# A change to a kernel

A Trainium2 kernel in raw Bass. Each change is traced through the code before it is run; then its result is given, and at the end why.

## The inputs

From the reference program:

~~~python
D_MODEL = 1024
BATCH = 1
SEQ = 1024
DEPTH = 2
A_HEADS = 8
A_HEAD_DIM = 64
A_WIDTH = A_HEADS * A_HEAD_DIM
IDX_HEADS = 8
IDX_DIM = 64
TOPK_MAX = 256
Q_BLOCK = 128
REL_BUCKETS = 32
REL_MAX_DIST = 128
B_HEADS = 4
B_KEY_DIM = 64
B_VAL_DIM = 128
B_KEY_WIDTH = B_HEADS * B_KEY_DIM
B_VAL_WIDTH = B_HEADS * B_VAL_DIM
GATE_RANK = 16
GATE_NORMALIZER = 16.0
GLA_CHUNK = 64
LRU_WIDTH = D_MODEL
LRU_BLOCKS = 4
LRU_BLOCK_DIM = LRU_WIDTH // LRU_BLOCKS
CONV_WIDTH = 4
LRU_C = 8.0
EPS = 1e-6
N_EVEN = (DEPTH + 1) // 2
N_ODD = DEPTH // 2
EVEN_SPLIT_SIZES = (
    A_WIDTH, A_WIDTH, A_WIDTH, A_WIDTH,
    IDX_HEADS * IDX_DIM, IDX_DIM, IDX_HEADS,
    B_KEY_WIDTH, B_KEY_WIDTH, B_VAL_WIDTH,
    B_VAL_WIDTH, GATE_RANK,
)
EVEN_IN = sum(EVEN_SPLIT_SIZES)
MIX_WIDTH_EVEN = A_WIDTH + B_VAL_WIDTH
kernel_name = "hybrid_dsa_gla_rglru_sandwich"
_drawn_inputs = setup_inputs
def setup_inputs(seed: int = 0) -> dict:
    key = jax.random.key(seed)
    ks = jax.random.split(key, 20)
    f32 = jnp.float32
    def nrm(k, shape, scale):
        return jax.random.normal(k, shape, f32) * scale
    u = jax.random.uniform(ks[16], (N_ODD, LRU_WIDTH), f32, 0.9, 0.999)
    a0 = u ** (1.0 / LRU_C)
    return {
        'x': nrm(ks[0], (BATCH, SEQ, D_MODEL), 1.0),
        'rel_bias': nrm(ks[1], (REL_BUCKETS, A_HEADS), 0.2),
        'pre_norm': 1.0 + nrm(ks[2], (DEPTH, D_MODEL), 0.05),
        'post_norm': 1.0 + nrm(ks[3], (DEPTH, D_MODEL), 0.05),
        'even_w_in': nrm(ks[4], (N_EVEN, D_MODEL, EVEN_IN), D_MODEL ** -0.5),
        'even_gate_w2': nrm(ks[5], (N_EVEN, GATE_RANK, B_KEY_WIDTH), GATE_RANK ** -0.5),
        'even_gate_b2': nrm(ks[6], (N_EVEN, B_KEY_WIDTH), 0.1),
        'even_w_out': nrm(ks[7], (N_EVEN, MIX_WIDTH_EVEN, D_MODEL), MIX_WIDTH_EVEN ** -0.5),
        'odd_w_in': nrm(ks[8], (N_ODD, D_MODEL, 2 * LRU_WIDTH), D_MODEL ** -0.5),
        'odd_conv_w': nrm(ks[9], (N_ODD, CONV_WIDTH, LRU_WIDTH), CONV_WIDTH ** -0.5),
        'odd_conv_b': nrm(ks[10], (N_ODD, LRU_WIDTH), 0.02),
        'odd_w_a': nrm(ks[11], (N_ODD, LRU_BLOCKS, LRU_BLOCK_DIM, LRU_BLOCK_DIM), LRU_BLOCK_DIM ** -0.5),
        'odd_b_a': nrm(ks[12], (N_ODD, LRU_WIDTH), 0.02),
        'odd_w_x': nrm(ks[13], (N_ODD, LRU_BLOCKS, LRU_BLOCK_DIM, LRU_BLOCK_DIM), LRU_BLOCK_DIM ** -0.5),
        'odd_b_x': nrm(ks[14], (N_ODD, LRU_WIDTH), 0.02),
        'odd_lambda': jnp.log(a0) - jnp.log1p(-a0),
        'odd_w_out': nrm(ks[15], (N_ODD, LRU_WIDTH, D_MODEL), LRU_WIDTH ** -0.5),
    }
def setup_inputs(seed=0):
    import zlib
    import numpy as np
    out = dict(_drawn_inputs(seed))
    spreads = {}
    factors = {'rel_bias': 3.087, 'odd_b_a': 22.387, 'odd_b_x': 8.0}
    for name, (base, spread) in spreads.items():
        noise = np.random.default_rng([zlib.crc32(name.encode()), seed]).standard_normal(out[name].shape)
        drawn = base * np.exp(spread * noise) if base else spread * noise
        out[name] = __import__('jax').numpy.asarray(drawn.astype(out[name].dtype))
    for name, factor in factors.items():
        out[name] = (out[name] * factor).astype(out[name].dtype)
    return out
~~~

## The kernel

This version passes the check below. Parts that the changes do not touch are left out, as marked.

~~~python
from contextlib import ExitStack, contextmanager
import numpy as np
import concourse.bass as bass
from concourse import mybir
F32 = mybir.dt.float32
F32R = mybir.dt.float32r
BF16 = mybir.dt.bfloat16
I32 = mybir.dt.int32
ALU = mybir.AluOpType
ACT = mybir.ActivationFunctionType
P = 128
T = 1024
D = 1024
NT = T // P
KD = D // P
HALF = 512
A_HEADS, A_DIM = 8, 64
PAIRS = A_HEADS // 2
TOPK = 256
B_HEADS, B_KEY, B_VAL = 4, 64, 128
CHUNK = 64
NCH = T // CHUNK
RANK = 16
BUCKETS, MAX_DIST = 32, 128
NEAR = 2 * P
LRU_BLOCKS = 4
EPS = 1e-6
LRU_C = 8.0
NEG = -3.0e38
AQ, AK, AV, AG = 0, 512, 1024, 1536
IQ, IK, BQ, BV, BG, BLR = 2048, 2560, 2632, 3144, 3656, 4168
IW_BLR_AT = 96
QBS = list(range(TOPK // P, NT))
GROUPS = ([2, 5, 7], [3, 4, 6])
COL = {qb: n for n, qb in enumerate(GROUPS[0] + GROUPS[1])}
BITS = 31
LOGIT_SCALE = (A_DIM ** -0.5, 1.0)
def pieces(w):
    return (1, w) if w <= HALF else (2, w // 2)
class Tally:
    def __init__(self, sem):
        self.sem, self.n = sem, 0
    def __call__(self, ins, by=1):
        ins.then_inc(self.sem, by)
        self.n = self.n + by
        return ins
@contextmanager
def rounds(eng, count, *per_round):
    bases = [t.n for t, _ in per_round]
    with eng.Fori(0, count) as i:
        for (t, step), base in zip(per_round, bases):
            t.n = base + i * step
        yield i
    for (t, step), base in zip(per_round, bases):
        t.n = base + count * step
def build(nc, x, rel_bias, pre_norm, post_norm, even_w_in, even_gate_w2, gate_b2, even_w_out,
          odd_w_in, odd_channels, odd_w_a, odd_w_x, odd_w_out, near_buckets, out):
    ctx = ExitStack()
    KB = 1024
    BASE = 16512
    R0, R1, R2, R3 = BASE, BASE + 64 * KB, BASE + 128 * KB, BASE + 168 * KB
    R4 = R3 + 39424
    def at(name, shape, dt, offset):
        return nc.alloc_sbuf_tensor_at(name, shape, dt, offset=offset)
    def dram(name, shape):
        return nc.dram_tensor(name, shape, F32).ap()
    def sem(name):
        return ctx.enter_context(nc.semaphore(name))
# ... lines 69 to 73 left out
    xc = at("xc", [P, 2, T], F32, R0 + 32 * KB)
    xcH = at("xcH", [P, 2, T], F32R, R0 + 40 * KB)
# ... lines 76 to 108 left out
    def score_of(qb):
        return score[:, sc_off[qb]:sc_off[qb] + (qb + 1) * P]
    def mask_of(qb):
        return mask[:, mk_off[qb]:mk_off[qb] + (qb + 1) * P]
# ... lines 113 to 117 left out
    SM = R1 + 40 * KB + 256
# ... lines 119 to 167 left out
    t_r = at("t_r", [P, T], F32, R3 + 12 * KB)
    t_i = at("t_i", [P, T], F32, R3 + 16 * KB)
    t_a = at("t_a", [P, T], F32, R3 + 20 * KB)
    t_t = at("t_t", [P, T], F32, R3 + 24 * KB)
    silu_g = at("silu_g", [P, 2, T], F32, R0 + 56 * KB)
    xr = at("xr", [P, T + 4], F32, R3 + 28 * KB)
# ... lines 174 to 189 left out
    conv_w = small[:, 68:100].rearrange("p (c j) -> p c j", j=4)
    conv_b, bias_a, bias_x = small[:, 100:108], small[:, 108:116], small[:, 116:124]
    lam, lam_e, lam_p, lam_n = (small[:, 124 + 8 * n:132 + 8 * n] for n in range(4))
    lam_z = small[:, 164:172]
    ps = ctx.enter_context(nc.psum_tensor("ps", [P, 8, HALF], F32))
# ... lines 195 to 200 left out
    def row(a):
        return bass.AP(tensor=a.tensor, offset=a.offset, ap=[[0, P], [1, D]])
    C_BQK, C_BV, C_AG, C_BG, C_AV, C_PAIR, C_WOE, C_ODD, C_WOO = 4, 8, 12, 16, 20, 24, 32, 40, 56
    def dst_slot(c):
        return c % 2 if C_PAIR <= c < C_WOE else c % 4
    Q_IQ, Q_MIX, Q_IW, Q_BQK, Q_BV, Q_AG, Q_BG, Q_GATE, Q_AV, Q_PAIR = 0, 8, 10, 11, 19, 35, 43, 51, 55, 71
    def used_up(c):
        if c < C_BQK:
            return 2 * c + 2
        if c < C_BV:
            return Q_BQK + 2 * (c - C_BQK) + 2
        if c < C_AG:
            return Q_BV + NT * ((c - C_BV) // 2 + 1)
        if c < C_AV:
            return Q_AG + 2 * (c - C_AG) + 2
        return Q_AV + NT * ((c - C_AV) // 2 + 1)
    small_in = sem("small_in")
    x_in = [sem("x_in0"), sem("x_in1")]
    raw_in = [sem("raw_in0"), sem("raw_in1")]
# ... lines 220 to 246 left out
    xr_ready, conv_done, xch_done, xcl_done = sem("xr_ready"), sem("conv_done"), sem("xch_done"), sem("xcl_done")
    odd_full, xr_pad, sgg_done, silu_g_done = sem("odd_full"), sem("xr_pad"), sem("sgg_done"), sem("silu_g_done")
    gate_full, gate_sig, decay_done, tanh_done, ratio_done, mult_done, y_done = (
        sem(n) for n in ("gate_full", "gate_sig", "decay_done", "tanh_done", "ratio_done", "mult_done", "y_done"))
# ... lines 251 to 253 left out
    S_BANK = [2, 4]
    def keys(qb):
        return max(NEAR, (qb + 1) * P)
    UNITS = [(e, qb) for e in range(2) for qb in range(NT)]
# ... lines 258 to 263 left out
    NU, NG = len(UNITS), len(TURNS)
    block = ctx.enter_context(nc.Block())
    @block.sync
    def _(sp):
        def load_raw(c):
            if c >= 2:
                sp.wait_ge(w_lo, c - 1)
            starts = {0: IQ, C_BQK: BQ, C_BV: BV, C_AG: AG, C_BG: BG, C_AV: AV}
            if c < C_PAIR:
                at_col = starts[c // 4 * 4] + c % 4 * P
                src = w_even[:, :, at_col:at_col + P]
            elif c < C_WOE:
                at_col = (AQ, AK)[c % 2] + (c - C_PAIR) // 2 * P
                src = w_even[:, :, at_col:at_col + P]
            elif c < C_ODD or c >= C_WOO:
                k = c - (C_WOE if c < C_ODD else C_WOO)
                w = even_w_out if c < C_ODD else odd_w_out
                sp.dma_start(raw_row[:, c % 2, :], w[0, k * P:(k + 1) * P, :]).then_inc(raw_in[c % 2], 16)
                return
            else:
                n, j = divmod(c - C_ODD, 4)
                at_col = j // 2 * D + (2 * n + j % 2) * P
                src = w_odd[:, :, at_col:at_col + P]
            sp.dma_start(raw[:, c % 2, :, :], src).then_inc(raw_in[c % 2], 16)
        def load_x(t):
            if t >= 2:
                sp.wait_ge(h_ready, t - 1)
            sp.dma_start(xt0[:, t % 2, :], x[0, t * P:(t + 1) * P, :]).then_inc(x_in[t % 2], 16)
# ... lines 292 to 317 left out
        for c in range(C_AG, C_AV):
            for hf in range(2):
                sp.wait_ge(proj_free, Q_AG + 2 * (c - C_AG) + hf + 1)
                sp.dma_start(gate_d[c - C_AG, :, hf * HALF:(hf + 1) * HALF], gst[:, hf, :]).then_inc(gate_out[hf], 16)
            if c + 3 < C_AV + 2:
                load_raw(c + 3)
# ... lines 324 to 331 left out
        for p in range(PAIRS):
# ... lines 333 to 340 left out
            for e in range(2):
# ... lines 342 to 344 left out
                for dst, half in ((qS[0:64, e, :], stH[src, 0, :]), (qS[64:P, e, :], stL[src, 0, :]),
                                  (kSH[0:64, e, :], stH[src, 1, :]), (kSH[64:P, e, :], stH[src, 1, :]),
                                  (kSL[0:64, e, :], stL[src, 1, :]), (kSL[64:P, e, :], stL[src, 1, :])):
                    sp.dma_start(dst.bitcast(F32), half.bitcast(F32)).then_inc(stacked[e], 16)
                if p:
                    sp.wait_ge(near_ready, NU * (p - 1) + NT * (e + 1))
# ... lines 351 to 373 left out
            if t >= 1 and t - 1 < NT:
                u = t - 1
                sp.wait_ge(x1_ready, u + 1)
                sp.dma_start(x1_d[u * P:(u + 1) * P, :], xt1[:, u % 2, :]).then_inc(x1_out[u % 2], 16)
        for e in range(2):
            sp.wait_ge(x1_out[e], 16 * NT // 2)
        sp.wait_ge(h1_ready, NT)
        def load_gates(n):
            for g, w in enumerate((odd_w_a, odd_w_x)):
                sp.dma_start(gw_raw[:, g, :, :], w[0, n].rearrange("(k p) e -> p k e", p=P)).then_inc(gw_in, 16)
        load_gates(0)
        for n in range(LRU_BLOCKS):
            for j in range(4):
                c = C_ODD + 4 * n + j + 2
                load_raw(c)
            if n + 1 < LRU_BLOCKS:
                sp.wait_ge(gw_lo, n + 1)
                load_gates(n + 1)
        sp.wait_ge(y_done, KD + 2)
        sp.dma_start(wpost[:, :], row(post_norm[1])).then_inc(row_in, 16)
        for t in range(2):
            sp.dma_start(xt2[:, t % 2, :], x1_d[t * P:(t + 1) * P, :]).then_inc(x2_in[t % 2], 16)
        for k in range(2, KD):
            load_raw(C_WOO + k)
        for t in range(NT):
            sp.wait_ge(x2_ready, t + 1)
            sp.dma_start(out[0, t * P:(t + 1) * P, :], tmp2[:, t % 2, :]).then_inc(o2_out[t % 2], 16)
            if t + 2 < NT:
                sp.dma_start(xt2[:, t % 2, :], x1_d[(t + 2) * P:(t + 3) * P, :]).then_inc(x2_in[t % 2], 16)
        for e in range(2):
            sp.wait_ge(o2_out[e], 16 * NT // 2)
    @block.gpsimd
    def _(pool):
        def low(c):
            pool.wait_ge(w_hi, c + 1)
            if C_WOE <= c < C_ODD or c >= C_WOO:
                k = c - (C_WOE if c < C_ODD else C_WOO)
                hi, lo = (woH, woL) if c < C_ODD else (w2oH, w2oL)
                pool.tensor_tensor(lo[:, k, :], raw_row[:, c % 2, :], hi[:, k, :].bitcast(F32), ALU.subtract).then_inc(w_lo, 1)
            else:
                s = dst_slot(c)
                pool.tensor_tensor(wL[:, s, :, :], raw[:, c % 2, :, :], wH[:, s, :, :].bitcast(F32), ALU.subtract).then_inc(w_lo, 1)
# ... lines 416 to 475 left out
        def low_pair(c, s):
            pool.wait_ge(w_hi, c + 1)
            pool.tensor_tensor(wL[:, s, :, :], raw[:, s, :, :], wH[:, s, :, :].bitcast(F32), ALU.subtract).then_inc(w_lo, 1)
        def near_bias(p, u):
            e, qb = UNITS[u]
            w = min(NEAR, (qb + 1) * P)
            if u % NT == 0:
                pool.wait_ge(near_in[e], 16 * p + 16)
            pool.wait_ge(s_masked, NU * p + u + 1)
            dst = mask_of(qb)[:, (qb + 1) * P - w:]
            pool.tensor_tensor(dst, nearm[:, qb, NEAR - w:NEAR], near[:, e, NEAR - w:NEAR], ALU.add).then_inc(near_ready, 1)
        with rounds(pool, PAIRS - 1) as p:
            for u in range(NU):
# ... lines 489 to 508 left out
        def low_odd(c, s):
            pool.wait_ge(w_hi, c + 1)
            pool.tensor_tensor(wL[:, s, :, :], raw[:, s % 2, :, :], wH[:, s, :, :].bitcast(F32), ALU.subtract).then_inc(w_lo, 1)
        def low_gates(n):
            pool.wait_ge(gw_hi, n + 1)
            pool.tensor_tensor(gwL[:, :, :, :], gw_raw[:, :, :, :], gwH[:, :, :, :].bitcast(F32), ALU.subtract).then_inc(gw_lo, 1)
        def odd_weights(n, last):
            low_odd(C_ODD + 4 * n + 2, 2)
            low_odd(C_ODD + 4 * n + 3, 3)
            low_gates(n)
            if not last:
                low_odd(C_ODD + 4 * n + 4, 0)
                low_odd(C_ODD + 4 * n + 5, 1)
# ... lines 522 to 533 left out
    def _(act):
        def high(c):
            act.wait_ge(raw_in[c % 2], 16 * (c // 2 + 1))
            if C_WOE <= c < C_ODD or c >= C_WOO:
                k = c - (C_WOE if c < C_ODD else C_WOO)
                if c < C_ODD:
                    act.wait_ge(proj_full, Q_PAIR + 4 * PAIRS)
                else:
                    act.wait_ge(odd_full, 5 + 8 * LRU_BLOCKS)
                act.activation((woH if c < C_ODD else w2oH)[:, k, :], raw_row[:, c % 2, :], ACT.Copy).then_inc(w_hi, 1)
                return
            if 4 <= c < C_PAIR + 2:
                act.wait_ge(proj_full, used_up(c - 4))
            act.activation(wH[:, dst_slot(c), :, :], raw[:, c % 2, :, :], ACT.Copy).then_inc(w_hi, 1)
        steps = Tally(act_step)
        def own(ins):
            steps(ins)
            act.wait_ge(act_step, steps.n)
        def square(t, tile, ss, junk):
            own(act.activation(junk[:, :], tile, ACT.Square, accum_out=ss[:, t:t + 1]))
        def root(t, ss, done):
            act.activation(rms[:, t:t + 1], ss[:, t:t + 1], ACT.Sqrt, bias=epst, scale=1.0 / D).then_inc(done, 1)
# ... lines 556 to 559 left out
        def norm0(t):
            act.wait_ge(x_in[t % 2], 16 * (t // 2 + 1))
            square(t, xt0[:, t % 2, :], ssq, junk0)
            root(t, ssq, rms_ready)
# ... lines 564 to 593 left out
        for hf in range(2):
# ... lines 595 to 650 left out
        for t in range(NT + 1):
            if t < NT:
                act.wait_ge(kn_full, t + 1)
                if t >= 2:
                    act.wait_ge(u_full, 2 * (t - 1))
                act.activation(kn[:, t % 2, :, :], ps[:, t % 2, 0:2 * P].rearrange("p (a n) -> p a n", a=2), ACT.Copy).then_inc(kn_ready, 1)
            if t:
                u = t - 1
# ... lines 659 to 663 left out
                for h in range(B_HEADS):
                    ins = act.activation(gjunk[:, h, :], ps[:, b, h * B_VAL:(h + 1) * B_VAL], ACT.Square,
                                         accum_out=gssq[:, u * B_HEADS + h:u * B_HEADS + h + 1])
                ins.then_inc(o_out, 1)
        act.wait_ge(o_out, NT)
        act.activation(grms, gssq, ACT.Sqrt, bias=epst, scale=1.0 / B_VAL).then_inc(o_out, 1)
        for s in range(2):
            high(C_AV + 2 * s + 2)
            high(C_AV + 2 * s + 3)
            for t in range(NT):
                q = Q_AV + NT * s + t
                act.wait_ge(proj_full, q + 1)
                act.activation(v[:, t, s * NEAR:(s + 1) * NEAR], ps[:, q % 2, 0:NEAR], ACT.Copy).then_inc(proj_free, 1)
        act.wait_ge(par_in, 16)
        own(act.activation(lam_e, lam, ACT.Abs))
        act.activation(lam_e, lam_e, ACT.Exp, scale=-1.0).then_inc(lam_1, 1)
        act.sem_inc(turn_out, 2)
        act.sem_inc(gate_sig, 1)
        def split_pair(f):
            j, hf = divmod(f, 2)
            act.activation(stH[:, j, hf * HALF:(hf + 1) * HALF], ps[:, 0, :], ACT.Copy, scale=LOGIT_SCALE[j]).then_inc(proj_high, 1)
        for f in range(4):
            act.wait_ge(proj_full, Q_PAIR + f + 1)
            split_pair(f)
        def high_pair(c, s, p):
            act.wait_ge(raw_in[s], 16 * (C_PAIR // 2 + p + 2))
            act.wait_ge(proj_full, Q_PAIR + 2 * (c - C_PAIR - 1))
            act.activation(wH[:, s, :, :], raw[:, s, :, :], ACT.Copy).then_inc(w_hi, 1)
        def attention(p, last):
            for u in range(NU + 1):
# ... lines 694 to 712 left out
                if u:
                    for g in per_unit[u - 1]:
                        first, m = TURNS[g]
                        act.wait_ge(turn_full, 3 + NG * p + g + 1)
                        act.wait_ge(pv_done, NG * p + g + 1)
                        act.activation(pT[:, g % 2, 0:m * P], ps[:, (1, 6)[g % 2], 0:m * P], ACT.Copy).then_inc(turn_out, 1)
        with rounds(act, PAIRS - 1) as p:
            attention(p, False)
        attention(PAIRS - 1, True)
        for k in range(KD):
            act.wait_ge(gt_in[k % 2], 16 * (k // 2 + 1))
            if k >= 2:
                act.wait_ge(mix_done, k - 1)
            act.activation(sg[:, k % 2, :], gt[:, k % 2, :], ACT.Sigmoid).then_inc(sig_done, 1)
        high(C_ODD)
        high(C_ODD + 1)
        act.wait_ge(mix_done, KD)
        def split_mix(t):
            if t >= 2:
                act.wait_ge(mix_full, t - 1)
            act.activation(msH[:, t % 2, :, :], mixT[:, :, t * P:(t + 1) * P], ACT.Copy).then_inc(ms_hi, 1)
        split_mix(0)
        split_mix(1)
        for t in range(NT + 1):
            if t < NT:
                b = S_BANK[t % 2]
                act.wait_ge(mix_full, t + 1)
                own(act.activation(junk2[:, :].rearrange("p (b w) -> p b w", b=2), ps[:, b:b + 2, :], ACT.Square, accum_out=ssq[:, t:t + 1]))
                root(t, ssq, post_rms)
                if t + 2 < NT:
                    split_mix(t + 2)
                act.wait_ge(x1_ready, t + 1)
                square(t, xt1[:, t % 2, :], ssq, junk2)
                root(t, ssq, rms1_ready)
            if t:
                u = t - 1
                act.wait_ge(h1_turned, u + 1)
                act.activation(h1H[:, :, u * P:(u + 1) * P], ps[:, 6:8, :].rearrange("p b (k n) -> p (b k) n", n=P),
                               ACT.Copy).then_inc(h1h_done, 1)
        act.wait_ge(xr_pad, 1)
        def high_odd(c, s, n):
            act.wait_ge(odd_full, 3 + 2 * (c - C_ODD - 2))
            act.activation(wH[:, s, :, :], raw[:, s % 2, :, :], ACT.Copy).then_inc(w_hi, 1)
        def odd_block(n, last):
            act.wait_ge(raw_in[0], 16 * (2 * n + C_ODD // 2 + 2))
            high_odd(C_ODD + 4 * n + 2, 2, n)
            act.wait_ge(raw_in[1], 16 * (2 * n + C_ODD // 2 + 2))
            high_odd(C_ODD + 4 * n + 3, 3, n)
            act.wait_ge(gw_in, 32 * n + 32)
            act.wait_ge(gate_full, 1 + 4 * n)
            act.activation(gwH[:, :, :, :], gw_raw[:, :, :, :], ACT.Copy).then_inc(gw_hi, 1)
            for j in range(2):
                for hf in range(2):
                    act.wait_ge(odd_full, 5 + 8 * n + 2 * j + hf + 1)
                    act.wait_ge(conv_done, 1 + 2 * n + j)
                    act.activation(xr[:, 3 + hf * HALF:3 + (hf + 1) * HALF], ps[:, hf, :], ACT.Copy).then_inc(xr_ready, 1)
                act.wait_ge(conv_done, 1 + 2 * n + j + 1)
                act.activation(xcH[:, j, :], xc[:, j, :], ACT.Copy).then_inc(xch_done, 1)
            if not last:
                act.wait_ge(raw_in[0], 16 * (2 * n + C_ODD // 2 + 3))
                high_odd(C_ODD + 4 * n + 4, 0, n)
            for j in range(2):
                act.wait_ge(y_done, 2 * n + j + 1)
                for hf in range(2):
                    act.wait_ge(odd_full, 5 + 8 * n + 4 + 2 * j + hf + 1)
                    act.activation(silu_g[:, j, hf * HALF:(hf + 1) * HALF], ps[:, hf, :], ACT.Sigmoid).then_inc(sgg_done, 1)
                if not last and j == 0:
                    act.wait_ge(raw_in[1], 16 * (2 * n + C_ODD // 2 + 3))
                    high_odd(C_ODD + 4 * n + 5, 1, n)
            for j in range(2):
                J = 2 * n + j
                act.wait_ge(y_done, J + 2)
                for g, dst, bias in ((0, t_r, bias_a), (1, t_i, bias_x)):
                    act.wait_ge(gate_full, 1 + 4 * n + 2 * j + g + 1)
                    b = S_BANK[g]
                    act.activation(dst[:, :].rearrange("p (b w) -> p b w", b=2), ps[:, b:b + 2, :], ACT.Sigmoid,
                                   bias=bias[:, bass.ds(J, 1)]).then_inc(gate_sig, 1)
                act.wait_ge(gate_sig, 1 + 4 * n + 2 * j + 1)
                act.activation(t_a[:, :], t_r[:, :], ACT.Exp, scale=lam_n[:, bass.ds(J, 1)]).then_inc(decay_done, 1)
                act.activation(t_t[:, :], t_r[:, :], ACT.Tanh, scale=lam_p[:, bass.ds(J, 1)]).then_inc(tanh_done, 1)
                act.wait_ge(ratio_done, J + 1)
                act.activation(t_r[:, :], t_t[:, :], ACT.Sqrt).then_inc(mult_done, 1)
        act.wait_ge(lam_3, 1)
        with rounds(act, LRU_BLOCKS - 1) as n:
            odd_block(n, False)
        odd_block(LRU_BLOCKS - 1, True)
        for k in range(KD):
            high(C_WOO + k)
        act.wait_ge(y_done, KD + 2)
        def split_y(t):
            if t >= 2:
                act.wait_ge(mix2_full, t - 1)
            act.activation(ysH[:, t % 2, :, :], y[:, :, t * P:(t + 1) * P], ACT.Copy).then_inc(ys_hi, 1)
        split_y(0)
        split_y(1)
        for t in range(NT):
            b = S_BANK[t % 2]
            act.wait_ge(mix2_full, t + 1)
            own(act.activation(junk3[:, :].rearrange("p (b w) -> p b w", b=2), ps[:, b:b + 2, :], ACT.Square, accum_out=ssq[:, t:t + 1]))
            root(t, ssq, post2_rms)
            if t + 2 < NT:
                split_y(t + 2)
    @block.vector
    def _(dve):
        steps = Tally(dve_step)
        def own(ins):
            steps(ins)
            dve.wait_ge(dve_step, steps.n)
        dve.sem_inc(s_masked, NT)
        dve.sem_inc(out_done, 1)
# ... lines 823 to 846 left out
        for hf in range(2):
# ... lines 848 to 855 left out
        for qb in QBS:
            w = (qb + 1) * P
            for h in range(A_HEADS):
                dve.wait_ge(relu_done, n + 1)
                if h == 0:
                    dve.tensor_scalar(score_of(qb), relu[:, n % 2, 0:w], wq[:, qb, h:h + 1], None, ALU.mult).then_inc(acc_done, 1)
                else:
                    dve.wait_ge(acc_done, n)
                    dve.scalar_tensor_tensor(score_of(qb), relu[:, n % 2, 0:w], wq[:, qb, h:h + 1], score_of(qb),
                                             ALU.mult, ALU.add).then_inc(acc_done, 1)
                n += 1
        dve.wait_ge(diag_done, len(QBS))
# ... lines 868 to 871 left out
        own(dve.tensor_copy(bit_i[:, 0:BITS - 1], bitf[:, 1:BITS]))
        def count(qb, threshold, op, dst):
            j = COL[qb]
            return steps(dve.tensor_scalar(junk1[:, j % 3, 0:(qb + 1) * P], score_of(qb), threshold, None, op, ALU.add,
                                           accum_out=dst[:, j:j + 1]))
        for g in range(2):
            for qb in GROUPS[g]:
                count(qb, 0.0, ALU.is_ge, cnt)
            dve.wait_ge(dve_step, steps.n)
        own(dve.tensor_scalar(rej[:, :], cnt[:, :], float(TOPK), -1.0, ALU.is_lt, ALU.mult))
        own(dve.tensor_scalar(cand[:, :], rej[:, :], 1 << 30, None, ALU.bitwise_xor))
        def settle(g, i, more):
            cols = slice(3 * g, 3 * g + 3)
            own(dve.tensor_scalar(rej[:, cols], cnt[:, cols], float(TOPK), bitf[:, i], ALU.is_lt, ALU.mult))
            if more:
                own(dve.scalar_tensor_tensor(cand[:, cols], cand[:, cols], bit_i[:, i], rej[:, cols],
                                             ALU.bitwise_xor, ALU.bitwise_xor))
            else:
                own(dve.tensor_tensor(cand[:, cols], cand[:, cols], rej[:, cols], ALU.bitwise_xor))
        for g in range(2):
            for qb in GROUPS[g]:
                count(qb, cand_f[:, COL[qb]:COL[qb] + 1], ALU.is_ge, cnt)
            dve.wait_ge(dve_step, steps.n)
        with rounds(dve, BITS - 1, (steps, 10)) as i:
            for g in range(2):
# ... lines 897 to 901 left out
        for g in range(2):
            for qb in GROUPS[g]:
                count(qb, cand_f[:, COL[qb]:COL[qb] + 1], ALU.is_gt, cnt)
            dve.wait_ge(dve_step, steps.n)
        own(dve.tensor_scalar(need[:, :], cnt[:, :], -1.0, float(TOPK), ALU.mult, ALU.add))
        for qb in QBS:
# ... lines 908 to 915 left out
        for hf in range(2):
# ... lines 917 to 932 left out
        for t in range(NT):
# ... lines 934 to 939 left out
            for c in (2 * t, 2 * t + 1):
# ... lines 941 to 947 left out
                for pr in range(2):
                    for e in range(2):
                        rows = slice(64 * e, 64 * e + 64)
                        ins = dve.scalar_tensor_tensor(state[rows, (c + 1) % 4, pr, :], state[rows, c % 4, pr, :],
                                                       decay[rows, pr, c:c + 1],
                                                       ps[rows, 6 + c % 2, pr * 2 * B_VAL + e * B_VAL:pr * 2 * B_VAL + (e + 1) * B_VAL],
                                                       ALU.mult, ALU.add)
                ins.then_inc(st_ready, 1)
        dve.wait_ge(o_out, NT + 1)
        dve.reciprocal(grstd, grms).then_inc(gla_norm, 1)
        dve.wait_ge(lam_1, 1)
        own(dve.tensor_scalar(lam_p, lam_e, 2.0, None, ALU.add))
# ... lines 960 to 969 left out
        own(dve.tensor_scalar(lam_n, lam_p, -LRU_C, None, ALU.mult))
        dve.tensor_scalar(lam_p, lam_p, LRU_C, None, ALU.mult).then_inc(lam_3, 1)
        def low_pair_result(f):
            j, hf = divmod(f, 2)
            cols = slice(hf * HALF, (hf + 1) * HALF)
            dve.scalar_tensor_tensor(stL[:, j, cols], ps[:, 0, :], LOGIT_SCALE[j], stH[:, j, cols].bitcast(F32),
                                     ALU.mult, ALU.subtract).then_inc(proj_free, 1)
# ... lines 977 to 980 left out
        def attention(p, last):
            for u in range(NU + 2):
                s = u % 2
                if u < NU:
# ... lines 985 to 998 left out
                    dve.wait_ge(s_masked, NT + NU * p + u + 1)
                    dve.tensor_scalar(nmx[:, s:s + 1], mx[:, s:s + 1], -1.0, None, ALU.mult).then_inc(max_ready, 1)
                if not last and u >= 5 and u % 4 == 1 and u // 4 - 1 < 4:
                    f = u // 4 - 1
# ... lines 1003 to 1008 left out
                if u >= 2:
# ... lines 1010 to 1012 left out
                    cols = a_nat[:, qb, :].rearrange("p (a e n) -> p a e n", e=2, n=A_DIM)[:, bass.ds(p, 1), e, :]
                    dve.tensor_scalar(cols, ps[:, 7:8, e * A_DIM:(e + 1) * A_DIM], rl[:, r:r + 1], None, ALU.mult).then_inc(out_done, 1)
        with rounds(dve, PAIRS - 1, (steps, NU)) as p:
            attention(p, False)
# ... lines 1017 to 1023 left out
        dve.wait_ge(row_in, 32)
        def after(t, full_rms, xt, tmp, x_in_sems, posts, xs, wait_out=None):
            b = S_BANK[t % 2]
            dve.wait_ge(full_rms, t + 1)
            own(dve.reciprocal(rstd[:, t:t + 1], rms[:, t:t + 1]))
            if wait_out is not None:
                wait_out()
            dve.scalar_tensor_tensor(tmp[:, t % 2, :].rearrange("p (b w) -> p b w", b=2), ps[:, b:b + 2, :], rstd[:, t:t + 1],
                                     wpost[:, :].rearrange("p (b w) -> p b w", b=2), ALU.mult, ALU.mult).then_inc(posts, 1)
            dve.wait_ge(posts, t + 1)
            dve.wait_ge(x_in_sems[t % 2], 16 * (t // 2 + 1))
            dst = xt if wait_out is None else tmp
            dve.tensor_tensor(dst[:, t % 2, :], xt[:, t % 2, :], tmp[:, t % 2, :], ALU.add).then_inc(xs, 1)
        for t in range(NT + 1):
            if t < NT:
                after(t, post_rms, xt1, tmp1, x1_in, post_done, x1_ready)
                dve.wait_ge(rms1_ready, t + 1)
                own(dve.reciprocal(rstd[:, t:t + 1], rms[:, t:t + 1]))
                if t >= 2:
                    dve.wait_ge(h1_turned, t - 1)
                dve.scalar_tensor_tensor(hn1[:, t % 2, :], xt1[:, t % 2, :], rstd[:, t:t + 1], wpre1[:, :],
                                         ALU.mult, ALU.mult).then_inc(h1_ready, 1)
            if t:
                u = t - 1
                dve.wait_ge(h1h_done, u + 1)
                toks = slice(u * P, (u + 1) * P)
                dve.tensor_tensor(h1L[:, :, toks], ps[:, 6:8, :].rearrange("p b (k n) -> p (b k) n", n=P),
                                  h1H[:, :, toks].bitcast(F32), ALU.subtract).then_inc(h1l_done, 1)
        dve.memset(xr[:, 0:3], 0.0).then_inc(xr_pad, 1)
        dve.wait_ge(mix_full, NT)
        with rounds(dve, LRU_BLOCKS, (steps, 2 * 3 + 2 * 5)) as n:
            for j in range(2):
                J = bass.ds(2 * n + j, 1)
                dve.wait_ge(xr_ready, 4 * n + 2 * j + 2)
                own(dve.tensor_scalar(xc[:, j, :], xr[:, 0:T], conv_w[:, J, 0], conv_b[:, J], ALU.mult, ALU.add))
                for i in range(1, 4):
                    ins = dve.scalar_tensor_tensor(xc[:, j, :], xr[:, i:i + T], conv_w[:, J, i], xc[:, j, :], ALU.mult, ALU.add)
                    if i < 3:
                        own(ins)
                    else:
                        ins.then_inc(conv_done, 1)
            for j in range(2):
                dve.wait_ge(xch_done, 2 * n + j + 1)
                dve.wait_ge(gate_full, 1 + 4 * n)
                dve.tensor_tensor(xcL[:, j, :], xc[:, j, :], xcH[:, j, :].bitcast(F32), ALU.subtract).then_inc(xcl_done, 1)
            for j in range(2):
                for hf in range(2):
                    cols = slice(hf * HALF, (hf + 1) * HALF)
                    dve.wait_ge(sgg_done, 4 * n + 2 * j + hf + 1)
                    dve.tensor_tensor(silu_g[:, j, cols], ps[:, hf, :], silu_g[:, j, cols], ALU.mult).then_inc(silu_g_done, 1)
            for j in range(2):
                dve.wait_ge(tanh_done, 2 * n + j + 1)
                own(dve.tensor_scalar(t_r[:, :], t_t[:, :], 1.0, None, ALU.add))
                own(dve.reciprocal(t_r[:, :], t_r[:, :]))
                dve.scalar_tensor_tensor(t_t[:, :], t_t[:, :], 2.0, t_r[:, :], ALU.mult, ALU.mult).then_inc(ratio_done, 1)
                dve.wait_ge(gate_sig, 1 + 4 * n + 2 * j + 2)
                own(dve.tensor_tensor(t_i[:, :], t_i[:, :], xc[:, j, :], ALU.mult))
                dve.wait_ge(mult_done, 2 * n + j + 1)
                own(dve.tensor_tensor(t_i[:, :], t_i[:, :], t_r[:, :], ALU.mult))
                dve.wait_ge(decay_done, 2 * n + j + 1)
                yt = y[:, bass.ds(2 * n + j, 1), :].rearrange("p a n -> p (a n)")
                own(dve.tensor_tensor_scan(yt, t_a[:, :], t_i[:, :], 0.0, ALU.mult, ALU.add))
                dve.tensor_tensor(yt, yt, silu_g[:, j, :], ALU.mult).then_inc(y_done, 1)
        dve.wait_ge(row_in, 48)
        for t in range(NT):
            def stored():
                if t >= 2:
                    dve.wait_ge(o2_out[t % 2], 16 * (t // 2))
            after(t, post2_rms, xt2, tmp2, x2_in, post2_done, x2_ready, stored)
    @block.tensor
    def _(pe):
        steps = Tally(pe_step)
        def own(ins):
            steps(ins)
            pe.wait_ge(pe_step, steps.n)
        def three(dst, lhs, rhs, k, nk):
            (lH, lL), (rH, rL) = lhs, rhs
            pe.matmul(dst, lH, rH, start=k == 0, stop=False)
            pe.matmul(dst, lH, rL, start=False, stop=False)
            return pe.matmul(dst, lL, rH, start=False, stop=k == nk - 1)
        def weights_first(bank, weights, hf, xs=(hH, hL), ks=range(KD)):
            cols = slice(hf * HALF, (hf + 1) * HALF)
            for k in ks:
                last = three(ps[:, bank, :], [w[:, k, :] for w in weights], [h[:, k, cols] for h in xs], k, KD)
            return last
        def column_chunk(c, s, q, parity):
            pe.wait_ge(w_lo, c + 1)
            for hf in range(2):
                pe.wait_ge(proj_free, q + hf - 1)
                weights_first((parity + hf) % 2, (wH[:, s], wL[:, s]), hf).then_inc(proj_full, 1)
# ... lines 1114 to 1116 left out
        pe.wait_ge(w2_in, 48)
        pe.matmul(ps[0:A_HEADS, 7, 0:3 * P], reltab[:, :], nbt[:, :], start=True, stop=True).then_inc(bias_sum, 1)
        pe.wait_ge(const_done, 3)
        def turn_h(t, src, first_bank, full):
            for k in range(KD):
                last = pe.transpose(ps[:, first_bank + k // 4, k % 4 * P:(k % 4 + 1) * P], src[:, t % 2, k * P:(k + 1) * P], ident[:, :])
            last.then_inc(full, 1)
# ... lines 1124 to 1137 left out
        for hf in range(2):
# ... lines 1139 to 1148 left out
        def stacked_product(b, w, q, kh, kl):
            banks, wb = pieces(w)
            for i in range(banks):
                pe.matmul(ps[:, b + i, 0:wb], q, kh[:, i * wb:(i + 1) * wb], start=True, stop=False)
                last = pe.matmul(ps[:, b + i, 0:wb], q, kl[:, i * wb:(i + 1) * wb], start=False, stop=True)
            return last
        n = 0
        for qb in QBS:
            for h in range(A_HEADS):
                if n >= 2:
                    pe.wait_ge(relu_done, n - 1)
                stacked_product(S_BANK[n % 2], (qb + 1) * P, iqS[:, h, qb * P:(qb + 1) * P], ikH, ikL).then_inc(sc_full, 1)
                n += 1
        for c in range(C_BQK, C_BV):
            column_chunk(c, c % 4, Q_BQK + 2 * (c - C_BQK), Q_BQK % 2)
        def tokens_first(s, q0, parity, c0):
            pe.wait_ge(w_lo, c0 + 2)
            for t in range(NT):
                pe.wait_ge(proj_free, q0 + t - 1)
                toks = slice(t * P, (t + 1) * P)
                for k in range(KD):
                    last = three(ps[:, (parity + t) % 2, 0:NEAR], (hH[:, k, toks], hL[:, k, toks]),
                                 (wH[:, 2 * s:2 * s + 2, k, :], wL[:, 2 * s:2 * s + 2, k, :]), k, KD)
                last.then_inc(proj_full, 1)
# ... lines 1173 to 1179 left out
        for pr in range(2):
            for hf in range(2):
                q = Q_GATE + 2 * pr + hf
                pe.wait_ge(proj_free, q - 1)
                pe.matmul(ps[:, q % 2, :], w2[rank_rows, pr, :], iwblr[rank_rows, hf * HALF:(hf + 1) * HALF],
                          start=True, stop=True).then_inc(proj_full, 1)
        pe.wait_ge(proj_free, Q_AV)
        pe.wait_ge(decs_ready, 2)
# ... lines 1188 to 1235 left out
        def pair_part(f, part, c):
            j, hf = divmod(f, 2)
            return weights_first(0, (wH[:, j], wL[:, j]), hf, ks=range(2 * part, 2 * part + 2))
# ... lines 1239 to 1299 left out
        def out_tile(t, s, mh, ml, woh, wol, lo_done, freed, full):
            pe.wait_ge(lo_done, t + 1)
            if freed is not None:
                pe.wait_ge(freed, t - 1)
            for hf in range(2):
                cols = slice(hf * HALF, (hf + 1) * HALF)
                for k in range(KD):
                    last = three(ps[:, S_BANK[s] + hf, :], (mh[:, s, k, :], ml[:, s, k, :]), (woh[:, k, cols], wol[:, k, cols]), k, KD)
            last.then_inc(full, 1)
        def turn_h1(t, s):
            pe.wait_ge(h1_ready, t + 1)
            if not (isinstance(t, int) and t == 0):
                pe.wait_ge(h1l_done, t)
            for k in range(KD):
                last = pe.transpose(ps[:, 6 + k // 4, k % 4 * P:(k % 4 + 1) * P], hn1[:, s, k * P:(k + 1) * P], ident[:, :])
            last.then_inc(h1_turned, 1)
# ... lines 1316 to 1359 left out
_WHOLE = ["x", "rel_bias", "pre_norm", "post_norm", "even_w_in", "even_gate_w2", "even_w_out", "odd_w_in",
          "odd_w_a", "odd_w_x", "odd_w_out"]
def laid_out(inputs):
    arrays = {name: np.ascontiguousarray(inputs[name]) for name in _WHOLE}
    def columns(a):
        a = np.asarray(a)
        return np.moveaxis(a.reshape(*a.shape[:-1], -1, P), (-1, -2), (0, 1)).reshape(P, -1)
    arrays["odd_channels"] = np.ascontiguousarray(np.concatenate(
        [columns(inputs[n][0]) for n in ("odd_conv_w", "odd_conv_b", "odd_b_a", "odd_b_x", "odd_lambda")], axis=1))
    arrays["gate_b2"] = np.ascontiguousarray(columns(inputs["even_gate_b2"][0]))
    arrays["near_buckets"] = near_bucket_table()
    return arrays
# ... lines 1372 to 1384 left out
def kernel(**inputs):
# ... lines 1386 to 1390 left out
    for name, a in arrays.items():
        feeds[f"in_{name}"] = a
        args[name] = nc.dram_tensor(f"in_{name}", a.shape, mybir.dt.from_np(a.dtype), kind="ExternalInput").ap()
    args["out"] = nc.dram_tensor("out_0", (1, T, D), F32, kind="ExternalOutput").ap()
# ... lines 1395 to 1398 left out
~~~

## The check

Each version is built for the chip and then run in the instruction-level simulator with its race detector on. The run must end, and the outputs must be finite and agree with the reference within bounds. A version can fail by a data race, a semaphore race, a deadlock, NaN or inf, wrong values, a read of memory that it has not written, or a refusal by the build. The simulator fills memory that was never written with NaN and refuses most reads of bytes that still belong to an earlier tile.

## Change 1, to the kernel above

~~~diff
--- before.py
+++ after.py
@@ -753,51 +753,88 @@
         def high_odd(c, s, n):
             act.wait_ge(odd_full, 3 + 2 * (c - C_ODD - 2))
             act.activation(wH[:, s, :, :], raw[:, s % 2, :, :], ACT.Copy).then_inc(w_hi, 1)
-        def odd_block(n, last):
-            act.wait_ge(raw_in[0], 16 * (2 * n + C_ODD // 2 + 2))
-            high_odd(C_ODD + 4 * n + 2, 2, n)
-            act.wait_ge(raw_in[1], 16 * (2 * n + C_ODD // 2 + 2))
-            high_odd(C_ODD + 4 * n + 3, 3, n)
+        def gates_of(n, j):
+            J = 2 * n + j
+            act.wait_ge(y_done, J + 2)
+            for g, dst, bias in ((0, t_r, bias_a), (1, t_i, bias_x)):
+                act.wait_ge(gate_full, 1 + 4 * n + 2 * j + g + 1)
+                b = S_BANK[g]
+                act.activation(dst[:, :].rearrange("p (b w) -> p b w", b=2), ps[:, b:b + 2, :], ACT.Sigmoid,
+                               bias=bias[:, bass.ds(J, 1)]).then_inc(gate_sig, 1)
+            act.wait_ge(gate_sig, 1 + 4 * n + 2 * j + 1)
+            act.activation(t_a[:, :], t_r[:, :], ACT.Exp, scale=lam_n[:, bass.ds(J, 1)]).then_inc(decay_done, 1)
+            act.activation(t_t[:, :], t_r[:, :], ACT.Tanh, scale=lam_p[:, bass.ds(J, 1)]).then_inc(tanh_done, 1)
+        def root_of(n, j):
+            act.wait_ge(ratio_done, 2 * n + j + 1)
+            act.activation(t_r[:, :], t_t[:, :], ACT.Sqrt).then_inc(mult_done, 1)
+        def xr_of(n, j):
+            for hf in range(2):
+                act.wait_ge(odd_full, 5 + 8 * n + 2 * j + hf + 1)
+                act.wait_ge(conv_done, 1 + 2 * n + j)
+                act.activation(xr[:, 3 + hf * HALF:3 + (hf + 1) * HALF], ps[:, hf, :], ACT.Copy).then_inc(xr_ready, 1)
+        def xch_of(n, j):
+            act.wait_ge(gate_full, 1 + 4 * n)
+            act.wait_ge(conv_done, 1 + 2 * n + j + 1)
+            act.activation(xcH[:, j, :], xc[:, j, :], ACT.Copy).then_inc(xch_done, 1)
+        def second_weights(n):
+            for m in (2, 3):
+                act.wait_ge(raw_in[m % 2], 16 * (2 * n + C_ODD // 2 + 2))
+                high_odd(C_ODD + 4 * n + m, m, n)
+        def gate_weights(n):
             act.wait_ge(gw_in, 32 * n + 32)
             act.wait_ge(gate_full, 1 + 4 * n)
             act.activation(gwH[:, :, :, :], gw_raw[:, :, :, :], ACT.Copy).then_inc(gw_hi, 1)
+        def next_weights(n, j):
+            act.wait_ge(raw_in[j], 16 * (2 * n + C_ODD // 2 + 3))
+            high_odd(C_ODD + 4 * n + 4 + j, j, n)
+        def silu_of(n, j):
+            act.wait_ge(y_done, 2 * n + j + 1)
+            for hf in range(2):
+                act.wait_ge(odd_full, 5 + 8 * n + 4 + 2 * j + hf + 1)
+                act.activation(silu_g[:, j, hf * HALF:(hf + 1) * HALF], ps[:, hf, :], ACT.Sigmoid).then_inc(sgg_done, 1)
+        def ahead(n, next_weights):
+            second_weights(n + 1)
+            gates_of(n, 0)
+            xr_of(n + 1, 0)
+            root_of(n, 0)
+            gates_of(n, 1)
+            xch_of(n + 1, 0)
+            xr_of(n + 1, 1)
+            root_of(n, 1)
+            gate_weights(n + 1)
+            xch_of(n + 1, 1)
             for j in range(2):
-                for hf in range(2):
-                    act.wait_ge(odd_full, 5 + 8 * n + 2 * j + hf + 1)
-                    act.wait_ge(conv_done, 1 + 2 * n + j)
-                    act.activation(xr[:, 3 + hf * HALF:3 + (hf + 1) * HALF], ps[:, hf, :], ACT.Copy).then_inc(xr_ready, 1)
-                act.wait_ge(conv_done, 1 + 2 * n + j + 1)
-                act.activation(xcH[:, j, :], xc[:, j, :], ACT.Copy).then_inc(xch_done, 1)
-            if not last:
-                act.wait_ge(raw_in[0], 16 * (2 * n + C_ODD // 2 + 3))
-                high_odd(C_ODD + 4 * n + 4, 0, n)
-            for j in range(2):
-                act.wait_ge(y_done, 2 * n + j + 1)
-                for hf in range(2):
-                    act.wait_ge(odd_full, 5 + 8 * n + 4 + 2 * j + hf + 1)
-                    act.activation(silu_g[:, j, hf * HALF:(hf + 1) * HALF], ps[:, hf, :], ACT.Sigmoid).then_inc(sgg_done, 1)
-                if not last and j == 0:
-                    act.wait_ge(raw_in[1], 16 * (2 * n + C_ODD // 2 + 3))
-                    high_odd(C_ODD + 4 * n + 5, 1, n)
-            for j in range(2):
-                J = 2 * n + j
-                act.wait_ge(y_done, J + 2)
-                for g, dst, bias in ((0, t_r, bias_a), (1, t_i, bias_x)):
-                    act.wait_ge(gate_full, 1 + 4 * n + 2 * j + g + 1)
-                    b = S_BANK[g]
-                    act.activation(dst[:, :].rearrange("p (b w) -> p b w", b=2), ps[:, b:b + 2, :], ACT.Sigmoid,
-                                   bias=bias[:, bass.ds(J, 1)]).then_inc(gate_sig, 1)
-                act.wait_ge(gate_sig, 1 + 4 * n + 2 * j + 1)
-                act.activation(t_a[:, :], t_r[:, :], ACT.Exp, scale=lam_n[:, bass.ds(J, 1)]).then_inc(decay_done, 1)
-                act.activation(t_t[:, :], t_r[:, :], ACT.Tanh, scale=lam_p[:, bass.ds(J, 1)]).then_inc(tanh_done, 1)
-                act.wait_ge(ratio_done, J + 1)
-                act.activation(t_r[:, :], t_t[:, :], ACT.Sqrt).then_inc(mult_done, 1)
+                if next_weights:
+                    next_weights(n + 1, j)
+                silu_of(n + 1, j)
         act.wait_ge(lam_3, 1)
-        with rounds(act, LRU_BLOCKS - 1) as n:
-            odd_block(n, False)
-        odd_block(LRU_BLOCKS - 1, True)
-        for k in range(KD):
+        second_weights(0)
+        xr_of(0, 0)
+        gate_weights(0)
+        xch_of(0, 0)
+        xr_of(0, 1)
+        xch_of(0, 1)
+        next_weights(0, 0)
+        silu_of(0, 0)
+        next_weights(0, 1)
+        silu_of(0, 1)
+        for_weights = LRU_BLOCKS - 2
+        with rounds(act, for_weights) as n:
+            ahead(n, next_weights)
+        ahead(for_weights, None)
+        n = LRU_BLOCKS - 1
+        for k in range(2):
             high(C_WOO + k)
+        gates_of(n, 0)
+        high(C_WOO + 2)
+        root_of(n, 0)
+        high(C_WOO + 3)
+        gates_of(n, 1)
+        high(C_WOO + 4)
+        high(C_WOO + 5)
+        root_of(n, 1)
+        high(C_WOO + 6)
+        high(C_WOO + 7)
         act.wait_ge(y_done, KD + 2)
         def split_y(t):
             if t >= 2:
@@ -1051,39 +1088,47 @@
                                   h1H[:, :, toks].bitcast(F32), ALU.subtract).then_inc(h1l_done, 1)
         dve.memset(xr[:, 0:3], 0.0).then_inc(xr_pad, 1)
         dve.wait_ge(mix_full, NT)
-        with rounds(dve, LRU_BLOCKS, (steps, 2 * 3 + 2 * 5)) as n:
-            for j in range(2):
-                J = bass.ds(2 * n + j, 1)
-                dve.wait_ge(xr_ready, 4 * n + 2 * j + 2)
-                own(dve.tensor_scalar(xc[:, j, :], xr[:, 0:T], conv_w[:, J, 0], conv_b[:, J], ALU.mult, ALU.add))
-                for i in range(1, 4):
-                    ins = dve.scalar_tensor_tensor(xc[:, j, :], xr[:, i:i + T], conv_w[:, J, i], xc[:, j, :], ALU.mult, ALU.add)
-                    if i < 3:
-                        own(ins)
-                    else:
-                        ins.then_inc(conv_done, 1)
+        def convolve(n, j):
+            J = bass.ds(2 * n + j, 1)
+            dve.wait_ge(xr_ready, 4 * n + 2 * j + 2)
+            own(dve.tensor_scalar(xc[:, j, :], xr[:, 0:T], conv_w[:, J, 0], conv_b[:, J], ALU.mult, ALU.add))
+            for i in range(1, 4):
+                ins = dve.scalar_tensor_tensor(xc[:, j, :], xr[:, i:i + T], conv_w[:, J, i], xc[:, j, :], ALU.mult, ALU.add)
+                if i < 3:
+                    own(ins)
+                else:
+                    ins.then_inc(conv_done, 1)
+        def split_and_silu(n):
             for j in range(2):
                 dve.wait_ge(xch_done, 2 * n + j + 1)
-                dve.wait_ge(gate_full, 1 + 4 * n)
                 dve.tensor_tensor(xcL[:, j, :], xc[:, j, :], xcH[:, j, :].bitcast(F32), ALU.subtract).then_inc(xcl_done, 1)
             for j in range(2):
                 for hf in range(2):
                     cols = slice(hf * HALF, (hf + 1) * HALF)
                     dve.wait_ge(sgg_done, 4 * n + 2 * j + hf + 1)
                     dve.tensor_tensor(silu_g[:, j, cols], ps[:, hf, :], silu_g[:, j, cols], ALU.mult).then_inc(silu_g_done, 1)
+        def recur(n, j):
+            dve.wait_ge(tanh_done, 2 * n + j + 1)
+            own(dve.tensor_tensor(t_r[:, :], t_a[:, :], t_a[:, :], ALU.mult))
+            dve.scalar_tensor_tensor(t_t[:, :], t_r[:, :], 1.0, t_t[:, :], ALU.add, ALU.mult).then_inc(ratio_done, 1)
+            dve.wait_ge(gate_sig, 1 + 4 * n + 2 * j + 2)
+            own(dve.tensor_tensor(t_i[:, :], t_i[:, :], xc[:, j, :], ALU.mult))
+            dve.wait_ge(mult_done, 2 * n + j + 1)
+            own(dve.tensor_tensor(t_i[:, :], t_i[:, :], t_r[:, :], ALU.mult))
+            dve.wait_ge(decay_done, 2 * n + j + 1)
+            yt = y[:, bass.ds(2 * n + j, 1), :].rearrange("p a n -> p (a n)")
+            own(dve.tensor_tensor_scan(yt, t_a[:, :], t_i[:, :], 0.0, ALU.mult, ALU.add))
+            dve.tensor_tensor(yt, yt, silu_g[:, j, :], ALU.mult).then_inc(y_done, 1)
+        for j in range(2):
+            convolve(0, j)
+        split_and_silu(0)
+        with rounds(dve, LRU_BLOCKS - 1, (steps, 2 * 3 + 2 * 4)) as n:
             for j in range(2):
-                dve.wait_ge(tanh_done, 2 * n + j + 1)
-                own(dve.tensor_scalar(t_r[:, :], t_t[:, :], 1.0, None, ALU.add))
-                own(dve.reciprocal(t_r[:, :], t_r[:, :]))
-                dve.scalar_tensor_tensor(t_t[:, :], t_t[:, :], 2.0, t_r[:, :], ALU.mult, ALU.mult).then_inc(ratio_done, 1)
-                dve.wait_ge(gate_sig, 1 + 4 * n + 2 * j + 2)
-                own(dve.tensor_tensor(t_i[:, :], t_i[:, :], xc[:, j, :], ALU.mult))
-                dve.wait_ge(mult_done, 2 * n + j + 1)
-                own(dve.tensor_tensor(t_i[:, :], t_i[:, :], t_r[:, :], ALU.mult))
-                dve.wait_ge(decay_done, 2 * n + j + 1)
-                yt = y[:, bass.ds(2 * n + j, 1), :].rearrange("p a n -> p (a n)")
-                own(dve.tensor_tensor_scan(yt, t_a[:, :], t_i[:, :], 0.0, ALU.mult, ALU.add))
-                dve.tensor_tensor(yt, yt, silu_g[:, j, :], ALU.mult).then_inc(y_done, 1)
+                recur(n, j)
+                convolve(n + 1, j)
+            split_and_silu(n + 1)
+        for j in range(2):
+            recur(LRU_BLOCKS - 1, j)
         dve.wait_ge(row_in, 48)
         for t in range(NT):
             def stored():
~~~

### Trace

1. The diff, in order.
- ACT: `odd_block` is split into `gates_of`, `root_of`, `xr_of`, `xch_of`, `second_weights`, `gate_weights`, `next_weights` and `silu_of`. They touch `t_r`, `t_i`, `t_a`, `t_t`, `xr`, `xcH`, `wH`, `gwH`, `silu_g` and banks 0 to 5.
- ACT: `ahead(n, ...)` interleaves gates of block n with columns of block n+1. It runs for n = 0, 1 in a loop and n = 2 after it.
- ACT tail: eight `high(C_WOO + k)` calls are placed around the gates and roots of block 3.
- DVE: `convolve`, `split_and_silu` and `recur` are separated and software-pipelined. The `gate_full` wait before `xcL` goes, and the ratio is computed from `t_a`.
- DVE: the step count per round becomes `2 * 3 + 2 * 4`. SP, Pool and PE are unchanged.

2. Step count. `convolve` has three `own` calls, two trips give 6. `recur` has `own` on the square, two `t_i` products and the scan, so 4, twice 8. The total 14 equals the declared step.

3. Ratio formula. With a = exp(-z) and t = tanh(z), t = (1 - a²)/(1 + a²). The old code forms 2t/(1+t) = 1 - a². The new code forms (a² + 1)·t, also 1 - a². The values agree and stay finite. DVE reads `t_a` after waiting only for `tanh_done`. Exp precedes Tanh on ACT, whose queue the Trainium skill's PSUM page calls strict FIFO. That wording is about the queue, so whether it also covers the landing of Exp's write is less than certain. The old code already let DVE overwrite `t_r` after `tanh_done` while Exp was its earlier reader, but that is only a write-after-read. This remains a small risk.

4. Does dropping `gate_full` before `xcL` expose PE's reads? `xch_of(n+1, j)` waits `gate_full >= 1 + 4 * (n+1)` before raising `xch_done`, and DVE waits for `xch_done`. For n+1 = 1, ACT needs 5, meaning all four gate products of block 0. The order is carried through ACT.

5. Is `xc` overwritten too soon? `recur(n, 0)` reads `xc[:, 0, :]` under `own`, then `convolve(n+1, 0)` writes it. Its readers on ACT and DVE in block n precede the gates. The same holds for j = 1. `xr_of(n+1, 0)` waits `conv_done >= 1 + 2*(n+1)`, so 3 for block 1, which is both convolutions of block 0. `xr` is safe.

6. Weight slots in `ahead(0)`. `second_weights(1)` takes chunks `C_ODD + 6` and `+7`, with `odd_full` waits 11 and 13. Chunks 2 and 3 of block 0 end at 11 and 13, so slots 2 and 3 are free. SP loads chunk +6 after `w_lo >= C_ODD + 5`, which Pool reaches through chunk +4, converted in the prologue. SP's earlier wait for `gw_lo >= 1` is met by `gate_weights(0)`. `gate_weights(1)` waits for `gate_full` 5. These close.

7. Circular wait between ACT and DVE in the steady state? `gates_of(n,0)` feeds `recur(n,0)`. ACT then does `xr_of(n+1,0)`, needing only PE and older convolutions, then `root_of(n,0)`. DVE finishes y and convolves. ACT's `gates_of(n,1)` waits `y_done >= 2n+3`, which that y supplies. `xch_of(n+1,0)` then finds `convolve(n+1,0)` done, `xr_of(n+1,1)` follows, and DVE goes through `recur(n,1)` once `root_of(n,1)` runs. `silu_of(n+1,j)` waits `2n+j+3`, exactly y(n,j). No cycle appears between these two engines. PE's loop body (lines 1316 to 1359) is left out and unchanged, so its own waits are not tested here.

8. The starting value of `y_done` is also unprinted, but is pinned. `gates_of` for J = 0 waits for 2 before any y exists, so the start is at least 2. The old `silu_of` wait `2 * n + j + 1` guards `silu_g[:, j]` against y(n-1, j), which ends at start + 2n + j - 1, so a start above 2 would defeat the guard. Start 2, final value 10 = `KD + 2`.

9. The ACT tail in block 3. The first calls are `high(56)` and `high(57)`, with C_WOO = 56. SP loads these as the last two trips of its n = 3 group: `c = 40 + 12 + j + 2`, giving 54, 55, 56, 57. Chunk 56 needs `w_lo >= 55`, which Pool gives. `odd_full >= 37` is met once all columns have run. Both proceed. Where `w2oH` lies is left out, so its overlap with other tensors cannot be checked.

10. Next come `gates_of(3, 0)` and `high(C_WOO + 2)`, that is chunk 58. It waits `raw_in[0] >= 16 * (58 // 2 + 1) = 480`. Even chunks 0 to 56 are 29 loads, giving 464. Who issues chunk 58? SP has
`sp.wait_ge(y_done, KD + 2)`
then the `wpost` and `xt2` loads, then
`for k in range(2, KD): load_raw(C_WOO + k)`.
So the load is issued only after `y_done` reaches 10.

11. Can `y_done` reach 10 while ACT stands at `high(58)`? After block 2, `y_done` is 8. DVE enters `recur(3, 0)`, raises `ratio_done` to 7, multiplies `t_i` by `xc`, then waits `mult_done >= 7`. That increment is in `root_of(3, 0)`, which ACT issues after `high(C_WOO + 2)`. ACT waits for SP's load, SP waits for `y_done` 10, DVE waits for ACT's Sqrt. `y_done` stays at 8. The cycle has three engines and no other producer: the only other incrementers of `raw_in[0]` are earlier chunks. In the old code all eight `high` calls came after both roots, so SP's wait could be met.

12. Forecast by weight. The stop in step 11 should occur on every schedule and rests entirely on printed lines plus the pinned start of `y_done`. The read of `t_a` under `tanh_done` and the unseen place of `w2oH` are only possible faults. The run is expected to hang in block 3 with ACT waiting at chunk 58.

Verdict before the run: it deadlocks (chance of passing: 3 in 100).

### Result

The version deadlocked.

~~~text
DeadlockException: Deadlock detected!
simulate(): machine quiescent with 14 timeline(s) still parked — deadlock:
  Core 0: ACT waits for SP, SP waits for DVE, DVE waits for ACT.
  The program has branches, so an instruction said to be still to come may never run.
  Core 0: ACT is stuck at I-2299 (EventSemaphore, just before kernel.py:543): raw_in0 (Sem103) is 464 and must be >= 480. SP I-513 (DMACopy, kernel.py:281) would add 16, but comes 3 instructions after I-509, where SP is stuck; 2 more instructions would add to it.
  Core 0: SP is stuck at I-509 (DMACopy, kernel.py:393): y_done 
~~~

## Trying a fix

Steps 9 to 11 found it. ACT needs raw_in0 at 480, which chunk 58 brings, but it is at 464; SP stands at the y_done wait (I-509) before that DMA (I-513), and DVE waits for ACT's Sqrt. The message is cut after y_done. Chunks 58 to 61 need loads before that wait.

~~~diff
--- before.py
+++ after.py
@@ -390,10 +390,10 @@
                 sp.wait_ge(gw_lo, n + 1)
                 load_gates(n + 1)
+        for k in range(2, KD):
+            load_raw(C_WOO + k)
         sp.wait_ge(y_done, KD + 2)
         sp.dma_start(wpost[:, :], row(post_norm[1])).then_inc(row_in, 16)
         for t in range(2):
             sp.dma_start(xt2[:, t % 2, :], x1_d[t * P:(t + 1) * P, :]).then_inc(x2_in[t % 2], 16)
-        for k in range(2, KD):
-            load_raw(C_WOO + k)
         for t in range(NT):
             sp.wait_ge(x2_ready, t + 1)
~~~

`load_raw(c)` waits for `w_lo` at c - 1, so each slot is reused only after Pool has read chunk c - 2, which ACT converts earlier. `wpost` and `xt2` stay behind `y_done`. Chunk 63 needs only chunk 61 converted, before the last root. The risks are a left-out Pool wait on `y_done` and `w2oH` or `w2oL` lying over live gate buffers; the `odd_full` guard makes the column inputs the likelier neighbour. Chance of passing: 82 in 100.

The patched version passed the check.

The pass confirms that the cycle is gone and that no left-out Pool wait or buffer overlap stopped this order in the simulator; it was not run on a chip. The forecast's neighbour of `w2oH` was a guess. The patch cures the fault and keeps all early conversions. The `wpost` and `xt2` loads now queue behind the six moved loads. The calls for chunks 58 to 61 could instead follow the last root on ACT, giving up their early conversion.

## Why change 1 failed

The deciding rule comes from the code: a wait must not precede, in its engine's program order, work that its own producer needs. SP's `y_done` wait also stood in the passing kernel, where all eight `high` calls followed both roots of block 3.

A chip would be harmed too: the waits cannot be satisfied, which the Trainium skill's page on debugging hangs lists as a cause of a kernel-level hang.

The trace in hindsight. Steps 10 and 11 decided it. One clause of step 11 is false: the other incrementers of `raw_in[0]` are not only earlier chunks. Chunks 60 and 62 add to it as well, the "2 more instructions" of the message. They stood behind the same `y_done` wait on SP, so the forecast is unchanged. ACT stopped at the first conversion whose load was behind that wait, so its waits before that call were met, `gates_of(3, 0)` included. Step 7 leaves PE's loop untested and step 9 the place of `w2oH`; both rest on left-out lines, and the patched version met no fault there. Step 8's start of `y_done` is inferred from guards. Step 3's doubt, DVE reading `t_a` after `tanh_done`, remains in the patched version, since only SP's load order was changed. The simulator raised nothing, which settles nothing about the chip.

To carry over. When a conversion that waits for a DMA is moved earlier on one engine, find where the issuing queue starts that DMA, and follow every wait ahead of it to see whether any needs work now behind the moved wait.
